# A change to a kernel

A Trainium2 kernel in Tile. Each change is traced through the code before it is run; then its result is given, and at the end why.

## The inputs

From the reference program:

~~~python
D_MODEL = 1024
BATCH = 1
SEQ = 512
DEPTH = 2
MIX_WIDTH = D_MODEL // 2
N_BRANCH = 3
A_HEAD_DIM = 64
A_HEADS = MIX_WIDTH // A_HEAD_DIM
A_WIDTH = A_HEADS * A_HEAD_DIM
A_RANK_W = 64
A_RANK_A = 64
A_RANK_G = 128
A_GN_EPS = 64e-5
B_KEY_DIM = 128
B_VAL_DIM = 128
B_HEADS = MIX_WIDTH // B_VAL_DIM
B_WIDTH = B_HEADS * B_VAL_DIM
B_CHUNK = 64
C_HEAD_DIM = 64
C_HEADS = MIX_WIDTH // C_HEAD_DIM
C_KV_HEADS = 2
C_WIDTH = C_HEADS * C_HEAD_DIM
IDX_HEADS = 4
IDX_DIM = C_HEAD_DIM
TOPK_MAX = 256
Q_BLOCK = 128
ROPE_THETA = 10000.0
D_FF = 2816
CONV_WIDTH = 3
NORM_EPS = 1e-6
A_COLS = 3 * A_WIDTH + A_RANK_W + A_RANK_A + A_RANK_G
B_COLS = 4 * B_WIDTH
C_COLS = C_WIDTH + 2 * C_KV_HEADS * C_HEAD_DIM + IDX_HEADS * IDX_DIM + IDX_DIM + IDX_HEADS
GATE_COLS = N_BRANCH * D_MODEL
IN_COLS = A_COLS + B_COLS + C_COLS + GATE_COLS
kernel_name = 'hybrid_rwkv7_hgrn2_dsa_block'
F32 = jnp.float32
_drawn_inputs = setup_inputs
def setup_inputs(seed: int = 0) -> dict:
    key = jax.random.key(seed)
    ks = iter(jax.random.split(key, 32))
    def nrm(shape, scale):
        return jax.random.normal(next(ks), shape, F32) * scale
    def uni(shape, lo, hi):
        return jax.random.uniform(next(ks), shape, F32, lo, hi)
    f2 = 2 * D_FF
    return {
        'x': nrm((BATCH, SEQ, D_MODEL), 1.0),
        'norm_mix_g': 1.0 + nrm((DEPTH, D_MODEL), 0.02),
        'w_in': nrm((DEPTH, D_MODEL, IN_COLS), D_MODEL ** -0.5),
        'a_mu': uni((DEPTH, A_COLS), 0.0, 1.0),
        'a_w0': uni((DEPTH, A_WIDTH), -5.0, 0.0),
        'a_w_up': nrm((DEPTH, A_RANK_W, A_WIDTH), 0.5 * A_RANK_W ** -0.5),
        'a_a0': nrm((DEPTH, A_WIDTH), 0.5),
        'a_a_up': nrm((DEPTH, A_RANK_A, A_WIDTH), 0.5 * A_RANK_A ** -0.5),
        'a_g_up': nrm((DEPTH, A_RANK_G, A_WIDTH), A_RANK_G ** -0.5),
        'a_k_k': 0.85 + nrm((DEPTH, A_WIDTH), 0.05),
        'a_k_a': 1.0 + nrm((DEPTH, A_WIDTH), 0.05),
        'a_r_k': nrm((DEPTH, A_HEADS, A_HEAD_DIM), 0.1),
        'a_gn_g': 1.0 + nrm((DEPTH, A_WIDTH), 0.02),
        'a_gn_b': nrm((DEPTH, A_WIDTH), 0.02),
        'b_lb_logits': nrm((DEPTH, B_HEADS * B_KEY_DIM), 1.0),
        'b_gn_g': 1.0 + nrm((DEPTH, B_WIDTH), 0.02),
        'w_branch': nrm((DEPTH, N_BRANCH, MIX_WIDTH, D_MODEL), MIX_WIDTH ** -0.5),
        'w_o': nrm((DEPTH, D_MODEL, D_MODEL), D_MODEL ** -0.5),
        'norm_ffn_g': 1.0 + nrm((DEPTH, D_MODEL), 0.02),
        'w_up': nrm((DEPTH, D_MODEL, f2), D_MODEL ** -0.5),
        'conv_w': nrm((DEPTH, CONV_WIDTH, f2), CONV_WIDTH ** -0.5),
        'conv_b': nrm((DEPTH, f2), 0.02),
        'w_down': nrm((DEPTH, D_FF, D_MODEL), D_FF ** -0.5),
        'norm_final_g': 1.0 + nrm((D_MODEL,), 0.02),
    }
def setup_inputs(seed=0):
    import zlib
    import numpy as np
    out = dict(_drawn_inputs(seed))
    spreads = {}
    factors = {'a_w_up': 3.794,
     'a_k_k': 3.387,
     'a_gn_g': 5.715,
     'a_gn_b': 5.148,
     'b_gn_g': 5.258,
     'norm_final_g': 8.461,
     'norm_ffn_g': 5.02,
     'conv_b': 4.824}
    for name, (base, spread) in spreads.items():
        noise = np.random.default_rng([zlib.crc32(name.encode()), seed]).standard_normal(out[name].shape)
        drawn = base * np.exp(spread * noise) if base else spread * noise
        out[name] = __import__('jax').numpy.asarray(drawn.astype(out[name].dtype))
    for name, factor in factors.items():
        out[name] = (out[name] * factor).astype(out[name].dtype)
    return out
~~~

## The kernel

This version passes the check below. Parts that the changes do not touch are left out, as marked.

~~~python
import math
from contextlib import ExitStack, contextmanager
import numpy as np
import concourse.bass as bass
import concourse.tile as tile
from concourse import mybir
from concourse._compat import with_exitstack
F32 = mybir.dt.float32
F32R = mybir.dt.float32r
I32 = mybir.dt.int32
AF = mybir.ActivationFunctionType
ALU = mybir.AluOpType
PSUM = bass.MemoryType.PSUM
P = 128
D = 1024
T = 512
KT = D // P
DEPTH = 2
MW = 512
D_FF = 2816
NF = D_FF // P
A0, B0, C0, G0 = 0, 1792, 3840, 4932
NORM_EPS = 1e-6
A_GN_EPS = 64e-5
CH = 64
NCH = T // CH
NEG = -1e30
FILL = -3e38
SENT = -3.3e38
TOPK = 128
NT, NRAW, NHL, NRT = 48, 3, 2, 3
def schedule(f):
    pt = 5.12
    out = [(0, 10.3, 2 * pt, f["common"]), (10.3, 26, 3 * pt, f["pa"][0])]
    a = 26.0
    for i in range(4):
        out.append((a + 120 * i, a + 120 * (i + 1), PAIR, f["a"][i]))
    c0, c1 = 95.0, 235.0
    out.append((c0, c1, CMIX, f["c"]))
    for i, (b0, b1) in enumerate(((c1, 300), (300, 370), (370, 450), (450, 510))):
        out.append((b0, b1, HEAD, f["b"][i]))
    def fill(t0, t1, *tasks):
        rate = (t1 - t0) / sum(c for c, _ in tasks)
        for c, m in tasks:
            out.append((t0, t0 + c * rate, c, m))
            t0 += c * rate
    pa, pb = [(3 * pt, m) for m in f["pa"]], [(4 * pt, m) for m in f["pb"]]
    fill(a, c0 - 1, (9 * pt, f["pc"]))
    fill(c0, c1 - 1, pa[1], (8 * pt, f["gb"]), pb[0], pa[2])
    fill(c1 + 1, 509, pb[1], pa[3], pb[2], (12 * pt, f["mc"]), pb[3], (8 * pt, f["ga"]))
    fill(511, 560, (4 * pt, f["mb"]), (4 * pt, f["ma"]))
    return out
PAIR, CMIX, HEAD = 64.0, 91.0, 32.0
def shape_constants():
    p = np.arange(P)
    cols, parts = {}, []
    def add(name, a):
        a = np.ascontiguousarray(a, np.float32).reshape(P, -1)
        cols[name] = (sum(x.shape[1] for x in parts), a.shape[1])
        parts.append(a)
    eye = np.eye(P)
    head = (p[:, None] // 64 == p[None, :] // 64).astype(np.float64)
    swap = (p[:, None] == (p[None, :] ^ 32)).astype(np.float64)
    add("ident", eye)
    add("ones", np.ones((P, P)))
# ... lines 66 to 68 left out
    add("center", eye - head / 64)
    s, t = p[:, None] % 64, p[None, :] % 64
    add("gmask", np.where(p[None, :] < 64, s < t, s <= t))
    add("causal_fill", np.where(p[None, :] <= p[:, None], 0.0, FILL))
    add("causal_neg", np.where(p[None, :] <= p[:, None], 0.0, NEG))
    r, c = p[:, None] % 32, np.arange(32)[None, :]
    add("eye32", r == c)
    for m in (1, 2, 4, 8, 16):
        low = (r // (2 * m) == c // (2 * m)) & (r // m % 2 == 1) & (c // m % 2 == 0)
        up = (r // (2 * m) == c // (2 * m)) & (r // m % 2 == 0) & (c // m % 2 == 1)
        add(f"low{m}", low)
        add(f"up{m}", up)
    half = 32
    inv = np.float32(10000.0) ** (-np.arange(half, dtype=np.float32) * np.float32(2.0 / 64))
    ang = np.arange(T, dtype=np.float32)[:, None] * inv[None, :].astype(np.float32)
    cos, sin = np.cos(ang).astype(np.float32).T, np.sin(ang).astype(np.float32).T
    rope = np.stack([cos[p % 32], np.where(p[:, None] % 64 < 32, -1.0, 1.0) * sin[p % 32]])
    return np.concatenate(parts, 1), cols, np.ascontiguousarray(rope, np.float32)
CONST, CCOL, ROPE = shape_constants()
CHEAD = CCOL["swap"][0]
VEC, CONV = {}, 4 * 2 * NF
def _vec_cols():
    at = 0
    for name, n in (("norm_mix_g", 8), ("a_mu", 14), ("a_w0", 4), ("a_a0", 4), ("a_k_k", 4), ("a_k_a", 4),
                    ("a_r_k", 4), ("a_gn_g", 4), ("a_gn_b", 4), ("lb0", 4), ("lb1", 4), ("b_gn_g", 4),
                    ("norm_ffn_g", 8), ("norm_final_g", 8)):
        VEC[name] = (at, n)
        at += n
    return at
NVEC = _vec_cols()
def lay_vectors(g):
    cols = []
    for lay in range(DEPTH):
        rows = {"lb0": g["b_lb_logits"][0], "lb1": g["b_lb_logits"][lay], "norm_final_g": g["norm_final_g"]}
        for name in VEC:
            v = rows[name] if name in rows else g[name][lay]
            cols.append(v.reshape(-1, P).T)
        for j in range(3):
            cols.append(g["conv_w"][lay, j].reshape(-1, P).T)
        cols.append(g["conv_b"][lay].reshape(-1, P).T)
    return np.ascontiguousarray(np.concatenate(cols, 1))
@with_exitstack
def tile_hybrid_trunk(ctx: ExitStack, tc: tile.TileContext, x, vectors, w_in, a_w_up, a_a_up, a_g_up, w_branch, w_o,
                      w_up, w_down, consts, rope_cs, out, taps=None, depth=DEPTH, verbose=False):
    nc = tc.nc
    pe, dve, act, pool = nc.tensor, nc.vector, nc.scalar, nc.gpsimd
    cp = ctx.enter_context(tc.tile_pool(name="cp", bufs=1))
    hp = ctx.enter_context(tc.tile_pool(name="hp", bufs=1))
    wp = ctx.enter_context(tc.tile_pool(name="wp", bufs=2))
    mm = ctx.enter_context(tc.tile_pool(name="mm", bufs=2, space=PSUM))
    lx = [ctx.enter_context(tc.tile_pool(name=f"lx{i}", bufs=3, space=PSUM)) for i in range(2)]
    at = {"main": 0, "feed": -4000000}
    now = ["main"]
    @contextmanager
    def prio(kind):
        at[now[-1]] = tc.cur_priority
        now.append(kind)
        tc.cur_priority = at[kind]
        try:
            yield
        finally:
            at[now.pop()] = tc.cur_priority
            tc.cur_priority = at[now[-1]]
    def bank():
        return mm.tile([P, T], F32, name="acc")
    def lane_bank(i):
        return lambda: lx[i].tile([P, T], F32, name=f"lane{i}")
    mbank = lane_bank(0)
    headsel = None
    def tap(name, ap, lo=None):
        if taps and name in taps:
            nc.sync.dma_start(taps[name], ap)
    cst = cp.tile([P, CONST.shape[1]], F32, name="cst")
    vct = cp.tile([P, vectors.shape[1]], F32, name="vct")
    act.dma_start(cst[:, :CHEAD], consts[:, :CHEAD])
    act.dma_start(vct, vectors)
    act.dma_start(cst[:, CHEAD:], consts[:, CHEAD:])
    def cc(name):
        o, n = CCOL[name]
        return cst[:, o:o + n]
    ident, ones = cc("ident"), cc("ones")
    eps_n, eps_a, one_c = (cc("eps")[:, i:i + 1] for i in range(3))
    upmask = {}
    mk = cp.tile([P, 5, 32], I32, name="upmask")
    for i, m in enumerate((1, 2, 4, 8, 16)):
        dve.tensor_copy(mk[:, i], cc(f"up{m}"))
        upmask[m] = mk[:, i]
    def row_tiles(tag, dt=F32):
        return [hp.tile([P, T], dt, name=f"{tag}{k}") for k in range(KT)]
    h = row_tiles("h")
    for k in range(KT):
        nc.sync.dma_start(h[k], x[k])
    gate_out = [[tc.dram_tile([P, T], F32, name=f"gate{n}_{k}") for k in range(KT)] for n in range(2)]
    hold = [tc.dram_tile([P, T], F32, name=f"hold{k}") for k in range(KT)]
    pbd = [cp.tile([P, 4, P], F32, name=f"pbd{i}") for i in range(2)]
    for t_ in pbd:
        pool.memset(t_, 0.0)
    def rsqrt(y, t, x):
        dve.tensor_scalar(y.bitcast(I32), x.bitcast(I32), 1, None, op0=ALU.logical_shift_right)
        dve.tensor_scalar(y.bitcast(I32), y.bitcast(I32), -1, 0x5f3759df, op0=ALU.mult, op1=ALU.add)
        for _ in range(3):
            dve.tensor_mul(t, y, y)
            dve.scalar_tensor_tensor(t, t, -0.5, x, op0=ALU.mult, op1=ALU.mult)
            dve.scalar_tensor_tensor(y, t, 1.5, y, op0=ALU.add, op1=ALU.mult)
    def group_sums(ps, sq, sel, n):
        for w in range(4):
            pe.matmul(ps[:, n * w:n * w + n], sq[:, w * P:(w + 1) * P], sel, start=True, stop=True)
    def spread(ps, y, n):
        m = P // n
        for w in range(4):
            for i in range(n):
                pe.matmul(ps[m * i:m * i + m, w * P:(w + 1) * P], y[:, n * w + i:n * w + i + 1].to_broadcast([P, m]),
                          ident, start=True, stop=True)
    def split(hi, lo, src, eng=None):
        act.copy(hi, src)
        (eng or pool).tensor_sub(lo, src, hi.bitcast(F32))
    def wload(src):
        kk, n = src.shape[0] // P, src.shape[1]
        with prio("feed"):
            raw = wp.tile([P, 1024], F32, name="wraw", bufs=NRAW)
            vr = views(raw, kk, n)
            nc.sync.dma_start(vr, src.rearrange("(k p) n -> p k n", p=P))
            hi = wp.tile([P, 1024], F32R, name="whi", bufs=NHL)
            lo = wp.tile([P, 1024], F32R, name="wlo", bufs=NHL)
            vh, vl = views(hi, kk, n), views(lo, kk, n)
            split(vh, vl, vr)
        return vh, vl
    def views(t_, kk, n):
        return t_[:, :kk * n].rearrange("p (k n) -> p k n", n=n)
    def big(ps, src, xh, xl, k0=0, first=True, last=True, c0=0, w=None):
        wh, wl = w or wload(src)
        n, kk = ps.shape[0], wh.shape[1]
        for k in range(kk):
            pe.matmul(ps, wh[:, k, c0:c0 + n], xh[k0 + k], start=first and k == 0, stop=False)
            pe.matmul(ps, wh[:, k, c0:c0 + n], xl[k0 + k], start=False, stop=False)
            pe.matmul(ps, wl[:, k, c0:c0 + n], xh[k0 + k], start=False, stop=last and k == kk - 1)
            yield 0.64
    vecs = []
    for lay in range(depth):
        o = lay * (NVEC + CONV)
        vecs.append((vct[:, o:o + NVEC], vct[:, o + NVEC:o + NVEC + CONV].rearrange("p (a b) -> p a b", a=4),
                     cp.tile([P, 64], F32, name=f"vex{lay}")))
    def col(lay, name, i=0):
        o, _ = VEC[name]
        return vecs[lay][0][:, o + i:o + i + 1]
    EX = {}
# ... lines 215 to 217 left out
    def ex(lay, name, i=0):
        o, _ = EX[name]
        return vecs[lay][2][:, o + i:o + i + 1]
    def derive(lay):
        v, _, e = vecs[lay]
        def vv(name):
            o, n = VEC[name]
            return v[:, o:o + n]
        def ee(name):
            o, n = EX[name]
            return e[:, o:o + n]
# ... lines 229 to 234 left out
        if lay > 0:
            d = cp.tile([P, 12], F32, name=f"lbt{lay}")
# ... lines 237 to 246 left out
    class Norm:
        def __init__(self, pool_, lay, name, hh=None, hl=None):
            self.pool, self.lay, self.name, self.hh, self.hl = pool_, lay, name, hh, hl
            self.acc = pool_.tile([P, T], F32, name="nacc", bufs=1)
        def take(self, k):
            g = col(self.lay, self.name, k)
            act.activation(self.hh[k], h[k], AF.Copy, scale=g)
            dve.scalar_tensor_tensor(self.hl[k], h[k], g, self.hh[k].bitcast(F32), op0=ALU.mult, op1=ALU.subtract)
            self.square(k)
        def square(self, k):
            if k == 0:
                act.activation(self.acc, h[k], AF.Square)
            else:
                sq = self.pool.tile([P, T], F32, name="nsq", bufs=2)
                act.activation(sq, h[k], AF.Square)
                dve.tensor_add(self.acc, self.acc, sq)
        def rows(self):
            rb = cp.tile([P, T], F32, name="nrb")
            ss = mbank()
            group_sums(ss, self.acc, ones[:, 0:1], 1)
            st = self.pool.tile([P, 12], F32, name="nst", bufs=1)
            ms, tt, y1 = (st[:, 4 * i:4 * i + 4] for i in range(3))
            dve.tensor_scalar(ms, ss[:, 0:4], 1.0 / D, NORM_EPS, op0=ALU.mult, op1=ALU.add)
            rsqrt(y1, tt, ms)
            ps = mbank()
            spread(ps, y1, 1)
            act.copy(rb, ps)
            self.rb = rb
        def scaled(self, k, u):
            dve.scalar_tensor_tensor(u, h[k], col(self.lay, self.name, k), self.rb, op0=ALU.mult, op1=ALU.mult)
    feed = dict(left=0, src=None, rb=None, tmp=None, then=None)
    def gates(lay, n, dst):
        g0 = G0 + n * D
        for d in range(KT):
            ps = bank()
            yield from big(ps, w_in[lay, :, g0 + d * P:g0 + d * P + P], uh, ul)
            t_ = rp.tile([P, T], F32, name="rt", bufs=NRT)
            with prio("feed"):
                act.activation(t_, ps, AF.Tanh, scale=0.5)
            act.dma_start(dst[d], t_)
    def merge(lay, n, ys, th, mg, done=None):
        g0 = G0 + n * D
        yh, yl = ys()
        if not mg:
            mg.extend(row_tiles("h"))
        for half in range(4):
            w = wload(w_branch[lay, n, :, half * 256:(half + 1) * 256])
            for j in range(2):
                d = half * 2 + j
                t_ = mg[d] if n == 2 else rp.tile([P, T], F32, name="rt", bufs=NRT)
                if th is None:
                    ps = bank()
                    yield from big(ps, w_in[lay, :, g0 + d * P:g0 + d * P + P], uh, ul)
                    with prio("feed"):
                        act.activation(t_, ps, AF.Tanh, scale=0.5)
                else:
                    with prio("feed"):
                        nc.sync.dma_start(t_, th[d])
                ps = bank()
                yield from big(ps, None, yh, yl, c0=j * P, w=w)
                with prio("feed"):
                    dve.scalar_tensor_tensor(t_, t_, 1.0, ps, op0=ALU.add, op1=ALU.mult)
                    if n != 2:
                        dve.tensor_add(mg[d], mg[d], t_)
                    if done:
                        done(d)
    def project(src, use):
        nonlocal uh, ul
        ps = bank()
        n = src.shape[1]
        ps = ps if n == P else ps[:n]
        late = feed["left"] > 0
        if late:
            yield from big(ps, src, *feed["src"])
            feed["left"] -= 1
        else:
            yield from big(ps, src, uh, ul)
        with prio("feed"):
            if late:
                t_ = feed["tmp"]()
                dve.tensor_mul(t_, ps, feed["rb"])
                ps = t_
            r = use(ps)
        if late and feed["left"] == 0:
            uh, ul = feed["then"]()
        return r
    def project_c(lay, st):
        hs = row_tiles("h")
        st.update(q=hs[0:4], kd=[t2(f"ck{i}") for i in range(2)], qi=hs[4:6], kid=hs[6], vn=hs[7],
                  win=mp.tile([P, 4, 4], F32, name="win"))
        cos, sin, swap = t2("cos"), t2("sin"), cc("swap")
        act.dma_start(cos, rope_cs[0])
        act.dma_start(sin, rope_cs[1])
        kid, kd, win = st["kid"], st["kd"], st["win"]
        every, lo_, hi_ = slice(0, P), slice(0, 64), slice(64, P)
        c0 = C0
        def rope(ps, n, outs):
            ts = rp.tile([P, T], F32, name="rt", bufs=NRT)
            act.copy(ts[:n], ps[:n])
            p2_ = bank()
            pe.matmul(p2_[:n], swap[:n, :n], ts[:n], start=True, stop=True)
            a = rp.tile([P, T], F32, name="ra")
            pool.tensor_mul(a[:n], ts[:n], cos[:n])
            dve.tensor_mul(ts[:n], p2_[:n], sin[:n])
            for dst, r in outs:
                dve.tensor_add(dst, a[r], ts[r])
        def index_keys(ps):
            wis = rp.tile([P, T], F32, name="ra")
            act.activation(wis[64:68], ps[64:68], AF.Copy, scale=0.0625)
            pw = bank()
            for tb in range(4):
                pe.transpose(pw[:, 4 * tb:4 * tb + 4], wis[64:68, tb * P:(tb + 1) * P], ident[64:68, 64:68])
            dve.tensor_copy(win, pw[:, 0:16].rearrange("p (b c) -> p b c", b=4))
            rope(ps, 64, [(kid[0:64], lo_), (kid[64:P], lo_)])
        def natural(dst):
            def use(ps):
                vt = rp.tile([P, T], F32, name="rt", bufs=NRT)
                act.copy(vt, ps)
                pv = bank()
                for tb in range(4):
                    pe.transpose(pv[:, tb * P:(tb + 1) * P], vt[:, tb * P:(tb + 1) * P], ident)
                dve.tensor_copy(dst, pv)
            return use
        def cols(o, n=P):
            return w_in[lay, :, c0 + o:c0 + o + n]
        for j in range(2):
            yield from project(cols(768 + P * j), lambda ps: rope(ps, P, [(st["qi"][j], every)]))
        yield from project(cols(1024, 68), index_keys)
        yield from project(cols(512), lambda ps: rope(ps, P, [(kd[0][0:64], lo_), (kd[0][64:P], lo_),
                                                              (kd[1][0:64], hi_), (kd[1][64:P], hi_)]))
        yield from project(cols(640), natural(st["vn"]))
        for j in range(4):
            yield from project(cols(P * j), lambda ps: rope(ps, P, [(st["q"][j], every)]))
    def branch_c(st, mbank, cbank, y):
        s2 = t2
        yh, yl = y
        q, kd, qi, kid, win = st["q"], st["kd"], st["qi"], st["kid"], st["win"]
        vn = st["vn"].rearrange("p (b c) -> p b c", b=4)
        def select(tb):
            S = P * (tb + 1)
            sc = s2("sc")
            for ih in range(4):
# ... lines 389 to 395 left out
                if ih == 0:
                    dve.tensor_scalar_mul(sc[:, :S], rl[:, :S], wc)
                else:
                    dve.scalar_tensor_tensor(sc[:, :S], rl[:, :S], wc, sc[:, :S], op0=ALU.mult, op1=ALU.add)
                yield S * 1.3e-3
            dve.tensor_add(sc[:, S - P:S], sc[:, S - P:S], cc("causal_fill"))
            m8 = mp.tile([P, 8], F32, name="m8")
            for _ in range(TOPK // 8):
# ... lines 404 to 408 left out
        def attend(tb, bias):
            S = P * (tb + 1)
            for kv in range(2):
                pr = [s2("pr") for g in range(4)]
                for g in range(4):
# ... lines 414 to 418 left out
                    st_ = mp.tile([P, 4], F32, name="cst", bufs=4)
# ... lines 420 to 428 left out
                for sb in range(tb + 1):
# ... lines 430 to 433 left out
                    pts = s2("pts")
                    act.copy(pts, pt)
                    for par in range(2):
                        pe.matmul(yp[64 * par:64 * par + 64, :256], vn[:, sb, kv * 64:kv * 64 + 64],
                                  pts[:, par * 256:par * 256 + 256], start=(sb == 0), stop=(sb == tb))
                    yield 0.9
                for i in range(2):
                    split(yh[2 * kv + i][:, tb * P:(tb + 1) * P], yl[2 * kv + i][:, tb * P:(tb + 1) * P],
                          yp[:, i * P:(i + 1) * P], dve)
        bias = cc("causal_neg")
        for tb in range(4):
            nxt = None
            if tb < 3:
                nxt = yield from select(tb + 1)
            yield from attend(tb, bias)
            bias = nxt
    DC = -math.exp(-0.5)
    def shift_mix(lay, mt, dst):
        def use(ps):
            act.activation(dst, ps, AF.Copy, scale=ex(lay, "omu", mt))
            dve.scalar_tensor_tensor(dst[:, 1:], ps[:, :T - 1], col(lay, "a_mu", mt), dst[:, 1:], op0=ALU.mult,
                                     op1=ALU.add)
        return use
    def common_a(lay, st):
        wa, gd = t2("wa"), t2("gd")
        for j, dst in enumerate((wa, gd)):
            yield from project(w_in[lay, :, A0 + 1536 + P * j:A0 + 1664 + P * j], shift_mix(lay, 12 + j, dst))
        act.activation(wa[0:64], wa[0:64], AF.Tanh)
        act.activation(gd, gd, AF.Tanh, scale=0.5)
        dve.tensor_scalar(gd, gd, 0.5, 0.5, op0=ALU.mult, op1=ALU.add)
        st["com"] = (wa, gd)
    def project_a(lay, pr, st):
        ts = []
        for i, nm in enumerate("rkv"):
            c0 = A0 + 512 * i + P * pr
            ts.append(t2(f"a{nm}"))
            yield from project(w_in[lay, :, c0:c0 + P], shift_mix(lay, 4 * i + pr, ts[-1]))
        st["rkv", pr] = ts
    def pair_a(lay, pr, st, lane, mbank, y):
        s2 = t2
        cbank = mbank
        r, k, v = st["rkv", pr]
        wa, gd = st["com"]
        c_ = slice(pr * P, (pr + 1) * P)
        wup = mp.tile([P, 2, P], F32, name="wug", bufs=2)
        with prio("feed"):
            act.dma_start(wup[0:64, 0], a_w_up[lay, :, c_])
            act.dma_start(wup[64:P, 0], a_a_up[lay, :, c_])
            act.dma_start(wup[:, 1], a_g_up[lay, :, c_])
        def ch(t):
            return t.rearrange("p (c t) -> p c t", t=CH)
# ... lines 485 to 498 left out
        gam = mp.tile([P, NCH, CH + 1], F32, name=f"gam{lane}")
# ... lines 500 to 508 left out
        rs = mp.tile([P, 24], F32, name=f"ars{lane}")
# ... lines 510 to 520 left out
        AR = [s2("AR").rearrange("p (c a t) -> p c a t", a=2, t=CH) for _ in range(2)]
        BK = [s2("BK").rearrange("p (c a t) -> p c a t", a=2, t=CH) for _ in range(2)]
# ... lines 523 to 533 left out
        def AR_(rows, c):
            return AR[c // 4][rows, c % 4]
        def BK_(rows, c):
            return BK[c // 4][rows, c % 4]
        def pack(name, n):
            p_ = s2(name).rearrange("p (n c t) -> p n c t", n=2, t=32)
            return [p_[:, i] for i in range(n)]
        (N, U), (Tt, X) = pack("NU", 2), pack("TX", 2)
        L21 = mp.tile([P, NCH, 32], F32, name=f"L21{lane}")
        def half_bank():
            return mbank()[:, :P].rearrange("p (c t) -> p c t", t=32)
        def bc(name):
            return cc(name).unsqueeze(1).to_broadcast([P, 4, 32])
        def quad(fn, n):
            for c in range(4):
                for q in range(4):
                    fn(c, q, slice(32 * q, 32 * q + 32))
                if c % 2:
                    yield n
        def sub(q):
            return slice(64 * (q // 2), 64 * (q // 2) + 64), slice(32 * (q % 2), 32 * (q % 2) + 32)
        for g in range(2):
            cg = slice(4 * g, 4 * g + 4)
            pn = half_bank()
            def f(c, q, o):
                rows, sb = sub(q)
                pe.matmul(pn[o, c], BK[g][rows, c, 0, sb], AR[g][rows, c, 0, sb], start=True, stop=True,
                          tile_position=(rows.start, o.start))
            yield from quad(f, 0.4)
            act.copy(N[:, cg], pn)
            dve.transpose(Tt[:, cg], N[:, cg])
            dve.tensor_mul(Tt[:, cg], Tt[:, cg], bc("low1"))
# ... lines 566 to 574 left out
        for hd in range(2):
            o = slice(64 * hd + 32, 64 * hd + 64)
            act.copy(L21[o], p21[o])
        yield 0.8
        VV = [s2("VV").rearrange("p (c d) -> p c d", c=4) for _ in range(2)]
        BKn = [s2("BKn").rearrange("p (c d) -> p c d", c=4) for _ in range(2)]
        for g in range(2):
            pv = cbank()
            for c in range(4):
                pe.matmul(pv[64:P, c * P:(c + 1) * P], v[:, (4 * g + c) * CH:(4 * g + c + 1) * CH], cc("center"),
                          start=True, stop=True)
            act.copy(VV[g][64:P], pv[64:P].rearrange("p (c d) -> p c d", c=4))
            pb = cbank()
            for c in range(4):
                pe.transpose(pb[:, c * P:(c + 1) * P], BK[g][:, c].rearrange("p a t -> p (a t)"), ident)
            act.copy(BKn[g], pb.rearrange("p (c d) -> p c d", c=4))
            yield 1.5
        Gs = [[s2("Gs").rearrange("p (c d) -> p c d", c=4) for _ in range(2)] for _ in range(2)]
        gmask = cc("gmask").unsqueeze(1).to_broadcast([P, 4, P])
        for hd in range(2):
            rows = slice(64 * hd, 64 * hd + 64)
# ... lines 596 to 608 left out
        LV = s2("LV").rearrange("p (c t) -> p c t", t=CH)
# ... lines 610 to 617 left out
        for m in (2, 4, 8, 16):
# ... lines 619 to 624 left out
            for g in range(2):
                cg = slice(4 * g, 4 * g + 4)
                pt = half_bank()
                yield from quad(lambda c, q, o: pe.matmul(pt[o, c], U[o, 4 * g + c], X[o, 4 * g + c], start=True,
                                                          stop=True, tile_position=(o.start, o.start)), 0.4)
                dve.tensor_add(Tt[:, cg], Tt[:, cg], pt)
# ... lines 631 to 637 left out
        for hd in range(2):
            o = slice(64 * hd, 64 * hd + 32)
            act.copy(X[o], p1[o])
        p2_ = mbank()[:, :256].rearrange("p (c t) -> p c t", t=32)
        for c in range(NCH):
# ... lines 643 to 647 left out
        for hd in range(2):
            lo_, hi_ = slice(64 * hd, 64 * hd + 32), slice(64 * hd + 32, 64 * hd + 64)
            dve.tensor_copy(Uf[lo_, :, 0:32], U[lo_])
            act.copy(Uf[lo_, :, 32:64], p2_[lo_])
            pool.memset(Uf[hi_, :, 0:32], 0.0)
            dve.tensor_copy(Uf[hi_, :, 32:64], U[hi_])
        SS = s2("SS").rearrange("p (c t) -> p c t", t=CH)
        for c in range(NCH):
# ... lines 656 to 659 left out
            else:
# ... lines 661 to 664 left out
                p1s = mp.tile([P, CH], F32, name=f"p1s{lane}")
                dve.tensor_add(p1s, p1[:, :64], LV[:, c])
            for hd in range(2):
# ... lines 668 to 670 left out
                if hd == 0:
                    act.copy(vv[0:64, cc_, rows], sa[0:64, :64])
                else:
                    dve.tensor_copy(vv[0:64, cc_, rows], sa[0:64, :64])
            if c < NCH - 1:
# ... lines 676 to 682 left out
                else:
                    Sg = mp.tile([P, CH], F32, name=f"Sg{lane}")
# ... lines 685 to 687 left out
        Y = mbank()
# ... lines 689 to 702 left out
        rs = mp.tile([P, 24], F32, name=f"ars{lane}")
# ... lines 704 to 707 left out
        yt = s2("yt")
        act.copy(yt, Y)
        dve.tensor_mul(yt, yt, yb)
        dve.tensor_scalar(yt, yt, col(lay, "a_gn_g", pr), col(lay, "a_gn_b", pr), op0=ALU.mult, op1=ALU.add)
# ... lines 712 to 718 left out
    def project_b(lay, hd, st):
        def cols(i):
            return w_in[lay, :, B0 + 512 * i + P * hd:B0 + 512 * i + P * hd + P]
        q, g, vi = t2("bq"), t2("bg"), t2("bvi")
        F, k = t2("bF"), t2("bk")
        def silu(ps):
            act.activation(g, ps, AF.Tanh, scale=0.5)
            dve.scalar_tensor_tensor(g, g, 1.0, ps, op0=ALU.add, op1=ALU.mult)
        def values(ps):
            vt = rp.tile([P, T], F32, name="rt", bufs=NRT)
            act.copy(vt, ps)
            pv = bank()
            for tb in range(4):
                pe.transpose(pv[:, tb * P:(tb + 1) * P], vt[:, tb * P:(tb + 1) * P], ident)
            dve.tensor_copy(vi, pv)
        yield from project(cols(1), lambda ps: gate_b(lay, hd, ps, F, k))
        yield from project(cols(0), lambda ps: act.copy(q, ps))
        yield from project(cols(3), silu)
        yield from project(cols(2), values)
        st["b", hd] = (q, F, k, g, vi.rearrange("p (b c) -> p b c", b=4))
    def gate_b(lay, hd, ps, F, k):
        sp = rp.tile([P, T], F32, name="ra")
# ... lines 741 to 743 left out
        dve.scalar_tensor_tensor(F, ps, 0.0, sp, op0=ALU.min, op1=ALU.subtract)
        dve.scalar_tensor_tensor(k, ps, 0.0, sp, op0=ALU.max, op1=ALU.add)
        if lay == 0:
            act.activation(k, k, AF.Exp, scale=-1.0)
        else:
            act.activation(k, k, AF.Exp, scale=-1.0, bias=ex(lay, "lbm", hd))
            act.activation(sp, F, AF.Abs, bias=ex(lay, "lbd", hd))
# ... lines 751 to 754 left out
    def head_b(lay, hd, st, lane, mbank, y):
        q, F, k, g, vi = st["b", hd]
        s2, cbank = t2, mbank
        pb = pbd[lane]
        def acc32(lhs, rhs):
            ps = mbank()
            for w in range(16):
                o = slice(32 * (w % 4), 32 * (w % 4) + 32)
                pe.matmul(ps[o, 32 * (w // 4):32 * (w // 4) + 32], lhs[:, 32 * w:32 * w + 32],
                          rhs[:, 32 * w:32 * w + 32], start=True, stop=True, tile_position=(0, o.start))
            return ps[:, :P].rearrange("p (w t) -> p w t", t=32)
        d32 = mp.tile([P, 4, 32], F32, name=f"d32{lane}")
        dve.tensor_mul(d32, acc32(k, q), cc("eye32").unsqueeze(1).to_broadcast([P, 4, 32]))
        off1 = off2 = None
        for lv in range(9):
            m = 1 << lv
            nb = T // (2 * m)
            def lu(t):
                tv = t.rearrange("p (b u m) -> p b u m", u=2, m=m)
                return tv[:, :, 0], tv[:, :, 1]
# ... lines 775 to 778 left out
            X, E = s2("bX"), s2("bE")
# ... lines 780 to 783 left out
            if m == 1:
                act.copy(Xl, kl)
            else:
                dve.tensor_sub(El, end, Fl)
                act.activation(El, El, AF.Exp)
# ... lines 789 to 791 left out
            if m <= 16:
                ps = acc32(X, X)
                dve.copy_predicated(d32, upmask[m].unsqueeze(1).to_broadcast([P, 4, 32]), ps)
            elif m == 32:
                ps = mbank()
# ... lines 797 to 804 left out
            elif m == 64:
                ps = mbank()
                for b in range(4):
                    pe.matmul(ps[0:64, 64 * b:64 * b + 64], Xl[:, b], Xu[:, b], start=True, stop=True)
                act.copy(pb[0:64, :, 64:P], ps[0:64, :256].rearrange("p (w t) -> p w t", t=64))
            elif m == 128:
                ps = mbank()
                for b in range(2):
                    pe.matmul(ps[:, P * b:P * b + P], Xl[:, b], Xu[:, b], start=True, stop=True)
                off1 = s2("off1")[:, :256].rearrange("p (w t) -> p w t", t=P)
                act.copy(off1, ps[:, :256].rearrange("p (w t) -> p w t", t=P))
            else:
                ps = mbank()
                for b in range(2):
                    pe.matmul(ps[:, 256 * b:256 * b + 256], Xl[:, 0, b * P:(b + 1) * P], Xu[:, 0], start=True,
                              stop=True)
                off2 = s2("off2").rearrange("p (w t) -> p w t", t=256)
                act.copy(off2, ps.rearrange("p (w t) -> p w t", t=256))
            yield 2.6
        for i in range(4):
            o = slice(32 * i, 32 * i + 32)
            dve.tensor_copy(pb[o, :, o], d32[o])
        ops = cbank()
        def pv(sb, t0, t1, rhs, first=False, last=False):
            pe.matmul(ops[:, t0:t1], vi[:, sb], rhs, start=first, stop=last, skip_group_check=True)
        pv(0, 256, 512, off2[:, 0], first=True)
        pv(1, 256, 512, off2[:, 1])
        pv(0, 128, 256, off1[:, 0])
# ... lines 833 to 839 left out
        rs = mp.tile([P, 12], F32, name=f"brs{lane}")
        dve.tensor_scalar(rs[:, 0:4], ss[:, 0:4], 1.0 / P, NORM_EPS, op0=ALU.mult, op1=ALU.add)
        rsqrt(rs[:, 4:8], rs[:, 8:12], rs[:, 0:4])
        rb = mbank()
        spread(rb, rs[:, 4:8], 1)
        yo = s2("by")
        dve.scalar_tensor_tensor(yo, ops, ex(lay, "bgh", hd), g, op0=ALU.mult, op1=ALU.mult)
        dve.tensor_mul(yo, yo, rb)
        y[hd] = yo
        tap(f"yb{hd}", yo)
        yield 8.0
    def ffn_up(lay, fw, hh, hl, hidden):
        cw = vecs[lay][1]
        def conv(ps, j):
            c = fw.tile([P, T], F32, name="fc", bufs=6)
            act.activation(c, ps, AF.Identity, bias=cw[:, 3, j:j + 1], scale=cw[:, 2, j:j + 1])
            dve.scalar_tensor_tensor(c[:, 1:], ps[:, :T - 1], cw[:, 1, j:j + 1], c[:, 1:], op0=ALU.mult, op1=ALU.add)
            dve.scalar_tensor_tensor(c[:, 2:], ps[:, :T - 2], cw[:, 0, j:j + 1], c[:, 2:], op0=ALU.mult, op1=ALU.add)
            return c
        for jb in range(NF):
            cg = drain(project(w_up[lay, :, jb * P:jb * P + P], lambda ps: conv(ps, jb)))
            act.activation(cg, cg, AF.Silu)
            o = D_FF + jb * P
            cv = drain(project(w_up[lay, :, o:o + P], lambda ps: conv(ps, NF + jb)))
            dve.tensor_mul(cv, cv, cg)
            hh[jb], hl[jb] = hidden(jb)
            split(hh[jb], hl[jb], cv)
    def ffn_down(lay, hh, hl, done):
        for d in range(KT):
            ps = bank()
            for k0, k1 in ((0, 8), (8, 16), (16, NF)):
                drain(big(ps, w_down[lay, k0 * P:k1 * P, d * P:d * P + P], hh, hl, k0=k0, first=k0 == 0,
                          last=k1 == NF))
            dve.tensor_add(h[d], h[d], ps)
            done(d)
    headsel = cc("headsum").rearrange("p (h d) -> p h d", h=2)[:, :, 0]
    def drain(gen):
        while True:
            try:
                next(gen)
            except StopIteration as e:
                return e.value
    def weave(tasks):
        runs = [[t0, i, t1, make, None, 0.0] for i, (t0, t1, cost, make) in enumerate(tasks)]
        costs = [t[2] for t in tasks]
        live = list(runs)
        while live:
            r = min(live, key=lambda x: (x[0], x[1]))
            if r[4] is None:
                r[4] = r[3]()
                r[5] = (r[2] - r[0]) / costs[r[1]]
                r.append(0.0)
            try:
                c = next(r[4])
                r[0] += c * r[5]
                r[6] += c
            except StopIteration:
                live.remove(r)
                if verbose:
                    print("task", r[1], "cost", round(r[6], 2), "given", costs[r[1]])
    def tapped(name):
        if taps and lay == 0 and name in taps:
            for k in range(KT):
                nc.sync.dma_start(taps[name][:, k], h[k])
    uh, ul = row_tiles("uh", F32R), row_tiles("ul", F32R)
    with tc.tile_pool(name="n0", bufs=1) as n0:
        nrm = Norm(n0, 0, "norm_mix_g", uh, ul)
        for k in range(KT):
            nrm.take(k)
        nrm.rows()
    for lay in range(depth):
        with ExitStack() as ls:
            mp = ls.enter_context(tc.tile_pool(name="mp", bufs=1))
            rp = ls.enter_context(tc.tile_pool(name="rp", bufs=1))
            def t2(name, dt=F32):
                return mp.tile([P, T], dt, name=name, tag="t", bufs=NT)
            for k in range(KT):
                act.dma_start(hold[k], h[k])
            us = [t2("us") for _ in range(KT)]
            for k in range(KT):
                nrm.scaled(k, us[k])
            def resplit(us=us):
                a, b = row_tiles("uh", F32R), row_tiles("ul", F32R)
                for k in range(KT):
                    split(a[k], b[k], us[k], dve)
                return a, b
            feed.update(left=5, src=(uh, ul), rb=nrm.rb, tmp=lambda: t2("late"), then=resplit)
            st, ys = {}, {0: {}, 1: {}}
            mg = []
            def pair_tiles():
                return [t2(f"yh{i}", F32R) for i in range(4)], [t2(f"yl{i}", F32R) for i in range(4)]
            def yc():
                if 2 not in ys:
                    ys[2] = pair_tiles()
                return ys[2]
            def yab(n):
                def make():
                    yh, yl = pair_tiles()
                    for i in range(4):
                        split(yh[i], yl[i], ys[n][i])
                    return yh, yl
                return make
            def halve(k):
                if k == 0:
                    st["m"] = row_tiles("uh", F32R), row_tiles("ul", F32R)
                mh, ml = (t_[k] for t_ in st["m"])
                act.activation(mh, mg[k], AF.Copy, scale=0.5)
                dve.scalar_tensor_tensor(ml, mg[k], 0.5, mh.bitcast(F32), op0=ALU.mult, op1=ALU.subtract)
            l0, l1 = lane_bank(0), lane_bank(1)
            weave(schedule(dict(
                common=lambda: common_a(lay, st),
                pa=[lambda i=i: project_a(lay, i, st) for i in range(4)],
                a=[lambda i=i: pair_a(lay, i, st, i % 2, l0, ys[0]) for i in range(4)],
                ga=lambda: gates(lay, 0, gate_out[0]),
                gb=lambda: gates(lay, 1, gate_out[1]),
                pc=lambda: project_c(lay, st),
                c=lambda: branch_c(st, l1, l1, yc()),
                mc=lambda: merge(lay, 2, yc, None, mg),
                pb=[lambda i=i: project_b(lay, i, st) for i in range(4)],
                b=[lambda i=i: head_b(lay, i, st, i % 2, l1, ys[1]) for i in range(4)],
                mb=lambda: merge(lay, 1, yab(1), gate_out[1], mg),
                ma=lambda: merge(lay, 0, yab(0), gate_out[0], mg, halve))))
            if taps and lay == 0:
                nc.sync.dma_start(taps["yc"], ys[2][0][0].bitcast(F32))
        with ExitStack() as fs:
            fb = fs.enter_context(tc.tile_pool(name="fb", bufs=1))
            fw = fs.enter_context(tc.tile_pool(name="fw", bufs=2))
            def hidden(j):
                return fb.tile([P, T], F32R, name=f"hh{j}"), fb.tile([P, T], F32R, name=f"hl{j}")
            mh, ml = st["m"]
            h = row_tiles("h")
            for k in range(KT):
                act.dma_start(h[k], hold[k])
            gh, gl = zip(*(hidden(NF - KT + k) for k in range(KT)))
            nrm = Norm(fw, lay, "norm_ffn_g", gh, gl)
            for d in range(KT):
                ps = bank()
                drain(big(ps, w_o[lay, :, d * P:d * P + P], mh, ml))
                dve.tensor_add(h[d], h[d], ps)
                nrm.take(d)
            tapped("h0a")
            nrm.rows()
            uh, ul = row_tiles("uh", F32R), row_tiles("ul", F32R)
            for k in range(KT):
                u = fw.tile([P, T], F32, name="fu", bufs=2)
                nrm.scaled(k, u)
                split(uh[k], ul[k], u)
            feed.update(left=4, src=(gh, gl), rb=nrm.rb, tmp=lambda: fw.tile([P, T], F32, name="fc", bufs=6),
                        then=lambda: (uh, ul))
            hh, hl = {}, {}
            ffn_up(lay, fw, hh, hl, hidden)
            if lay + 1 < depth:
                gh, gl = row_tiles("uh", F32R), row_tiles("ul", F32R)
                nrm = Norm(fw, lay + 1, "norm_mix_g", gh, gl)
                ffn_down(lay, hh, hl, nrm.take)
                uh, ul = gh, gl
            else:
                nrm = Norm(fw, 0, "norm_final_g")
                ffn_down(lay, hh, hl, nrm.square)
            nrm.rows()
            tapped("h0b")
    with tc.tile_pool(name="op", bufs=1) as op:
        for k in range(KT):
            u = op.tile([P, T], F32, name=f"o{k}")
            nrm.scaled(k, u)
            (nc.sync if k % 2 else act).dma_start(out[k], u)
_INS = ["x", "vectors", "w_in", "a_w_up", "a_a_up", "a_g_up", "w_branch", "w_o", "w_up", "w_down", "consts", "rope"]
def layouts(inputs):
    g = {name: np.asarray(a) for name, a in inputs.items()}
    g["x"] = np.ascontiguousarray(g["x"][0].T).reshape(KT, P, T)
    g["vectors"] = lay_vectors(g)
    g["consts"], g["rope"] = CONST, ROPE
    return {name: np.ascontiguousarray(g[name]) for name in _INS}
def kernel(**inputs):
# ... lines 1014 to 1017 left out
    for name, a in layouts(inputs).items():
        arrays[f"in_{name}_dram"] = a
        args.append(nc.dram_tensor(f"in_{name}_dram", a.shape, mybir.dt.from_np(a.dtype), kind="ExternalInput").ap())
    args.append(nc.dram_tensor("out_dram", (KT, P, T), F32, kind="ExternalOutput").ap())
    with tile.TileContext(nc) as tc:
        tile_hybrid_trunk(tc, *args)
    r = _run(nc, [arrays], core_ids=[0])
    return np.ascontiguousarray(r.results[0]["out_dram"].reshape(1, D, T).transpose(0, 2, 1))
~~~

## The check

Each version is built for the chip and then run in the instruction-level simulator with its race detector on. The run must end, and the outputs must be finite and agree with the reference within bounds. A version can fail by a data race, a semaphore race, a deadlock, NaN or inf, wrong values, a read of memory that it has not written, or a refusal by the build. The simulator fills memory that was never written with NaN and refuses most reads of bytes that still belong to an earlier tile. Tile gives a tile its slot at its first write; tiles of one tag take their slots in the order in which the code first writes them, while other ready work may be reordered; a deadlock over slots is found when the kernel is built. The race detector takes semaphore waits and drains, with what follows from them, as order. Queue order serves between TensorE's matmuls and transposes, except in the row-tile case below; on another engine it does not order a compute instruction's write after an earlier compute instruction's read, whatever the distance. It also counts as data races, when nothing orders them, two engines on one PSUM bank and 32-partition quadrant, reads included; two matmuls from different row tiles of one tiling mode into one bank and quadrant; and two Pool instructions in which different Q7 cores both read or both write the same 16 partitions, the cores being counted from each operand's start partition. A wait on an engine's compute instruction covers its earlier compute instructions. Most reads of SBUF or PSUM bytes last written under another tensor's name are refused, padding included.

## Change 1, to the kernel above

~~~diff
--- before.py
+++ after.py
@@ -28,7 +28,7 @@
 FILL = -3e38
 SENT = -3.3e38
 TOPK = 128
-NT, NRAW, NHL, NRT = 48, 3, 2, 3
+NT, NRAW, NHL, NRT = 38, 3, 2, 3
 def schedule(f):
     pt = 5.12
     out = [(0, 10.3, 2 * pt, f["common"]), (10.3, 26, 3 * pt, f["pa"][0])]
~~~

### Trace

1. The diff has one hunk: `NT, NRAW, NHL, NRT = 38, 3, 2, 3`. NT falls from 48 to 38; NRAW, NHL and NRT keep their values. NT is read in one printed place, `mp.tile([P, T], dt, name=name, tag="t", bufs=NT)`, so tag "t" of pool `mp` loses ten slots of 512 x 4 = 2048 bytes per partition. No operand, shape, bank or hand-written semaphore changes.

2. Space: the pool shrinks by 20480 bytes per partition, tag "t" in it from 98304 to 77824. No allocation grows, so the change cannot exhaust SBUF.

3. Ordering on reuse: does a shorter ring let a write overtake a read? A tile takes its slot only when the earlier tile's accessors are released, and Tile generates those waits. Fewer slots means more waiting, not a missing wait. A race does not follow.

4. The open question is whether more than 38 tiles of the tag must be held when the next one is first written. Start of a layer: `us` holds 8, then come `wa`, `gd`, three of r/k/v and a transient "late". `resplit` frees `us` after the fifth late project. That is about 14 tiles, so the first trips fit.

5. Long-lived holders: `st["com"] = (wa, gd)` is 2 tiles until pair 3 has used them. `pair_tiles()` for `yc` is 8, written by `attend` and read until `merge(lay, 2, yc, ...)`. The `yt`-side outputs in `ys[0]` and `ys[1]` are read by `ma` and `mb` at the end, one more per finished pair or head. `st["rkv", pr]` is 3 and `st["b", hd]` is 5 while waiting for their consumers.

6. One pair's printed tiles: AR 2, BK 2, NU 1, TX 1, VV 2, BKn 2, Gs 4, LV 1, SS 1, besides r, k, v and the output `yt`. AR through Gs are 14 together when the Gs are written. Uf and other intermediates have allocations left out and are not counted.

7. Times. `fill(c0, c1 - 1, ...)` spreads 18 pt over 139: pa[1] 95-118, gb 118-180, pb[0] 180-211, pa[2] 211-234. Branch C runs 95-235 and pair 1 146-266.

8. Middle trip, near 205-230. Branch C: 8 of yh/yl, 2 of ck, 4 of pr, 1 of pts, plus a bias or score tile, 16. `wa`, `gd`: 2. Pair 0's output: 1. Head 0's F, k, q, g, vi: up to 5. Pair 2's r, k, v as pa[2] proceeds: up to 3. Pair 1: 14 at its Gs, more with LV and SS. The sum is 16+2+1+5+3+14 = 41, over 38 and under 48.

9. Second place, near 318. `fill(c1 + 1, 509, ...)` spreads 35 pt over 272: pb[1] 236-267, pa[3] 267-290, pb[2] 290-321, mc 321-415. Held: com 2, pair outputs 2, pair 3's r/k/v 3, head 1's five plus bX and bE 7, head 0's output 1, four of pb[2], yc 8: 27. Pair 2's 14 makes 41 again.

10. Can later work drain the ring early? Merge 2 needs no "t" tile and would free the 8 of yc, but its "acc" banks come after those of pb[2], whose `use(ps)` writes "t" tiles that are themselves waiting; with two "acc" buffers the banks stay held. `attend` cannot free pr without writing `pts`. `head_b` takes bX and bE at each level. The recurrence of a pair could run ahead once its Gs exist and release some tiles, so the exact overlap of the peaks carries slack; the exact pair stage at those times rests on left-out lines.

11. Correction to step 8: not every tile counted need coincide, since r, k, v of pa[2] arrive after 211. Against that, the uncounted pair intermediates add to the total. Both places stay around or above 38.

12. Last trip: after 510 only ys[0], ys[1] and the merge pairs remain, 8 + 8 + 8 = 24 at most. It fits.

13. Forecast: space and ordering close. The ring is short by a few tiles at two points where the holders' last readers sit behind tiles of the same tag, which come in code order. That is a slot cycle, found when the kernel is built. The remaining doubt is the work that can run ahead and the unseen pair lines.

Verdict before the run: it deadlocks (chance of passing: 24 in 100).

### Result

The version deadlocked.

~~~text
DeadlockException: Deadlock detected!
Tile Gs_4447 (needed by I-4520, InstTensorTensor from kernel.py::601) is waiting for a slot of tag 't' of pool 'mp' (bufs=38); all of that tag's slots are held by AR_4207, AR_4208, BKn_4343, BKn_4344, Gs_4444, Gs_4445, Gs_4446, NU_4258, TX_4259, VV_4341, VV_4342, ak_4103, ar_3106, ar_4013, av_3424, av_4190, bF_3604, bF_4238, bg_3602, bk_3605, bk_4239, bq_3601, bq_4235, bvi_3603, by_4185, gd_268, km_4097, wa_267, yh0_1346, yh1_1347, yh2_1348, yh3_1349, yl0_1350, yl1_1351, yl2_1352, yl3_1353, yt_1966, yt_3832.
Tile whi_5202 (needed by I-5204, InstTensorCopy from kernel.py::183) is waiting for a slot of tag 'whi' (without tag= or offset=, a tile's tag is its name) of pool 'wp' (bufs=2); all of that tag's slots are held by whi_4756, whi_5010.
Tile h0_7766 (needed by I-7774, InstDMACopy from kernel.py::972) is waiting for a slot of tag 'h0' (without tag= or offset=, a tile's tag is its name) of pool 'hp' (bufs=1); all of that tag's slots are held by h0_4746.
Tile acc_4945 (needed by I-4946, InstMatmult from kernel.py::202) is waiting for a slot of tag 'acc' (without tag= or offset=, a tile's tag is its name) of pool 'mm' (bufs=2); all of that tag's slots are held by acc_4493, acc_4772.
Tile wraw_5462 (needed by I-5463, InstDMACopy from kernel.py::190) is waiting for a slot of tag 'wraw' (without tag= or offset=, a tile's tag is its name) of pool 'wp' (bufs=3); all of that tag's slots are held by wraw_5200, wraw_5207, wraw_5357.
If the tiles on a line above must be live at the same time, raise bufs= for their tag or give some of them another tag.
  line 1022, in kernel: with tile.TileContext(nc) as tc:
~~~

## Why change 1 failed

Another version passed the same check. Against the failing version (the hunks that bear on the fault; 9 others are left out):

~~~diff
--- before.py
+++ after.py
@@ -28,11 +28,11 @@
 FILL = -3e38
 SENT = -3.3e38
 TOPK = 128
-NT, NRAW, NHL, NRT = 38, 3, 2, 3
+NT, NRAW, NHL, NRT = 44, 2, 3, 3
 def schedule(f):
     pt = 5.12
     out = [(0, 10.3, 2 * pt, f["common"]), (10.3, 26, 3 * pt, f["pa"][0])]
-    a = 26.0
+    a = 26.5
     for i in range(4):
         out.append((a + 120 * i, a + 120 * (i + 1), PAIR, f["a"][i]))
     c0, c1 = 95.0, 235.0
~~~

The cause is `NT` falling to 38 for `t2`'s tag, `mp.tile([P, T], dt, name=name, tag="t", bufs=NT)`. The message counts 38 holders:
- `wa`, `gd`: 2
- two `yt` pair outputs: 2
- eight `yh`/`yl` from `yc()`: 8
- head 0's `by`: 1
- head 1's `bq`, `bg`, `bvi`, `bF`, `bk`: 5
- the next head's `bq`, `bF`, `bk`: 3
- pair 3's `ar`, `ak`, `av`: 3
- pair 2's `ar`, `av`, `km`, two `AR`, `NU`, `TX`, two `VV`, two `BKn` and three `Gs`: 14

The ring therefore lacks the 39th tile, the fourth `Gs` (`Gs_4447`).

The assignment to heads and pairs is read from ids and task order. Each holder's last reader, likely, stands behind a later first write of the same tag. `yc`'s tiles wait for merge 2, which needs "acc" banks; the two held likely belong to `project_b`, whose `use(ps)` must write further "t" tiles. The `whi`, `wraw`, `acc` and `h0` waits follow from that.

First writes of one tag keep code order, as the settled Tile rule says, so no later tile of the tag can be written ahead of `Gs_4447`. The passing version has 44 slots in hunk 1, and 48 protected the kernel before. Which of the other edits matter is not run.

On a chip. The build stops while the instructions are being ordered, so no program exists and nothing reaches a chip.

The trace in hindsight. Step 9 decided it: pair 2 beside head 1, head 2's projections, pair 3's tiles and `yc`. Its total is false: "27" and "41 again" include `bX`, `bE`, four `pb[2]` tiles and two `BK`. The message lists no `bX`, `bE` or `BK` and three `pb[2]` tiles, so 24, plus 14 for pair 2, of which `ar`, `av` and `km` are three: 38. "over 272" is 509 - 236 = 273. Step 11's "Both places stay around or above 38" is unproved for the first place: the build got past step 8's point, so that sum of 41 was not simultaneous. Step 13's "short by a few tiles" holds at least as one, but its "at two points" is false for the first, which the build got past. Step 6's "14 together" is false too: the message holds no `BK` beside three `Gs`, so with the fourth `Gs` its list comes to 12. The doubt over work running ahead is settled: it did not free the slot that `Gs_4447` needs. `km` and the `Gs` writer rest on left-out lines.

To carry over. When `bufs` of one widely shared tag is lowered, list which tiles are held at the busiest overlap of interleaved tasks, and check whether each holder's last reader sits behind a later first write of that tag.
